# A change to a kernel

A Trainium2 kernel in Tile. Each change is traced through the code before it is run; then its result is given, and at the end why.

## The inputs

From the reference program:

~~~python
D_MODEL = 1024
BATCH = 1
SEQ = 128
DEPTH = 2
DEC_BATCH = 1
DEC_SEQ = 512
PAST_LEN = 128
GRID_W = 64
FNET_GROUPS = 4
FNET_GDIM = 64
FNET_WIDTH = FNET_GROUPS * FNET_GDIM
RET_HEADS = 6
RET_DK = 64
RET_DV = 64
HG_HEADS = 6
HG_DK = 64
HG_DV = 64
RET_WIDTH = RET_HEADS * RET_DV
HG_WIDTH = HG_HEADS * HG_DV
MIX_WIDTH = FNET_WIDTH + RET_WIDTH + HG_WIDTH
IN_SIZES = (FNET_WIDTH,
            RET_HEADS * RET_DK, RET_HEADS * RET_DK, RET_WIDTH, RET_WIDTH,
            HG_HEADS * HG_DK, HG_HEADS * HG_DK, HG_HEADS * HG_DK, HG_WIDTH, HG_WIDTH)
IN_WIDTH = sum(IN_SIZES)
D_FF = -(-(8 * D_MODEL) // (3 * 256)) * 256
CHUNK = 64
ROPE_BASE = 10000.0
LN_EPS = 1e-5
N_MOD = 6
ALPHA = (2 * DEPTH) ** 0.25
BETA = (8 * DEPTH) ** -0.25
kernel_name = "hybrid_fnet_retnet_hgrn2_diffusion_step"
_drawn_inputs = setup_inputs
def setup_inputs(seed: int = 0) -> dict:
    key = jax.random.key(seed)
    ks = jax.random.split(key, 17)
    f32 = jnp.float32
    def nrm(k, shape, s):
        return s * jax.random.normal(k, shape, f32)
    base_decay = np.log(-np.log(1.0 - 2.0 ** (-5.0 - np.arange(RET_HEADS))))
    return {
        "x_prompt": nrm(ks[0], (BATCH, SEQ, D_MODEL), 1.0),
        "x_sample": nrm(ks[1], (DEC_BATCH, DEC_SEQ, D_MODEL), 1.0),
        "c": nrm(ks[2], (DEC_BATCH, D_MODEL), 1.0),
        "state_ret": nrm(ks[3], (DEC_BATCH, DEPTH, 2, RET_HEADS, RET_DK, RET_DV), 0.5),
        "state_hgrn": nrm(ks[4], (DEC_BATCH, DEPTH, 2, HG_HEADS, HG_DK, HG_DV), 0.5),
        "c_ctx": nrm(ks[5], (D_MODEL,), 1.0),
        "w_mod": nrm(ks[6], (DEPTH, D_MODEL, N_MOD * D_MODEL), 0.5 * D_MODEL ** -0.5),
        "b_mod": nrm(ks[7], (DEPTH, N_MOD * D_MODEL), 0.02),
        "w_in": nrm(ks[8], (DEPTH, D_MODEL, IN_WIDTH), D_MODEL ** -0.5),
        "w_out": nrm(ks[9], (DEPTH, MIX_WIDTH, D_MODEL), BETA * MIX_WIDTH ** -0.5),
        "ret_log_decay": jnp.asarray(base_decay, f32) + nrm(ks[10], (DEPTH, 2, RET_HEADS), 0.05),
        "hg_lower_bound": nrm(ks[11], (2, DEPTH, HG_HEADS * HG_DK), 1.0),
        "ln_g": 1.0 + nrm(ks[12], (DEPTH, 2, D_MODEL), 0.02),
        "ln_b": nrm(ks[13], (DEPTH, 2, D_MODEL), 0.02),
        "w_gate": nrm(ks[14], (DEPTH, D_MODEL, D_FF), D_MODEL ** -0.5),
        "w_up": nrm(ks[15], (DEPTH, D_MODEL, D_FF), D_MODEL ** -0.5),
        "w_down": nrm(ks[16], (DEPTH, D_FF, D_MODEL), BETA * D_FF ** -0.5),
    }
def setup_inputs(seed=0):
    import zlib
    import numpy as np
    out = dict(_drawn_inputs(seed))
    spreads = {}
    factors = {'state_ret': 7.103, 'state_hgrn': 169.257}
    for name, (base, spread) in spreads.items():
        noise = np.random.default_rng([zlib.crc32(name.encode()), seed]).standard_normal(out[name].shape)
        drawn = base * np.exp(spread * noise) if base else spread * noise
        out[name] = __import__('jax').numpy.asarray(drawn.astype(out[name].dtype))
    for name, factor in factors.items():
        out[name] = (out[name] * factor).astype(out[name].dtype)
    return out
~~~

## The kernel

This version passes the check below. Parts that the changes do not touch are left out, as marked.

~~~python
from collections import deque
from contextlib import ExitStack
import concourse.bass as bass
import concourse.tile as tile
from concourse import mybir
from concourse._compat import with_exitstack
F32 = mybir.dt.float32
F32R = mybir.dt.float32r
BF16 = mybir.dt.bfloat16
U8 = mybir.dt.uint8
AF = mybir.ActivationFunctionType
ALU = mybir.AluOpType
L = 2
D = 1024
T = 640
NK = 8
NFF = 22
GROUPS = (((0, 4), (4, 4), (8, 4), (12, 4), (16, 6)), ((0, 6), (6, 5), (11, 5), (16, 6)))
ALPHA = float((2 * L) ** 0.25)
EPS = 1e-5
P = dict(pf=(0,), hf=0, hf4=2, vr0=1.0, vr=3.0, ew=5, lm=3, beg=12.0, dve=7.9, pace0=2.8, pace1=3.3, pace2=2.9, r=6.5, b=6.5, lev=2.4, v=6.1, hn=2.9, mixm=6.0, co=3.5, rco=4.0, rcs=3.0, norm=3.0)
HALVES = ((0, 256), (256, 384))
HH = (slice(0, 512), slice(512, 1024))
SWAP16 = [i ^ 16 for i in range(32)]
def pick(t2, p0, p1, off, dims):
    b = t2[p0:p1, 0:1]
    return bass.AP(b.tensor, b.offset + off, [list(list(b.ap)[0])] + [list(d) for d in dims])
class Slots:
    def __init__(self):
        self.rings, self.idle, self.held, self.size, self.n = {}, {}, {}, {}, 0
    def add(self, pool, kind, size, n, own=False):
        for i in range(n):
            self.rings[self.n] = (pool.ring(size, name=f"{kind}_{i}"), own)
            self.idle.setdefault(kind, deque()).append((self.n, self.n))
            self.n += 1
        self.size[kind] = size // 4
    def drop(self, *kinds):
        for kind in kinds:
            self.idle[kind] = deque(e for e in self.idle[kind] if not self.rings[e[1]][1])
    def lasting(self, kind):
        return [e for e in self.idle[kind] if not self.rings[e[1]][1]]
    def move(self, kind, to):
        e = self.lasting(kind)[0]
        self.idle[kind].remove(e)
        self.idle.setdefault(to, deque()).append(e)
        self.size[to] = self.size[kind]
    def view(self, kind, i, name, shape, dt):
        t = self.rings[i][0].tile([128, self.size[kind]], dt, name=name)
        n = 1
        for d in shape[1:]:
            n *= d
        v = t[:, 0:n]
        if len(shape) > 2:
            ax = "abcd"[:len(shape) - 1]
            v = v.rearrange(f"p ({' '.join(ax)}) -> p {' '.join(ax)}", **dict(zip(ax, shape[1:])))
        self.held[id(v)] = (kind, i, v)
        return v
    def get(self, kind, name, shape, dt=F32):
        assert self.idle[kind], f"no {kind} for {name}: {[n for n in self.names(kind)]}"
        return self.view(kind, self.idle[kind].popleft()[1], name, shape, dt)
    def names(self, kind):
        return [str(v.tensor.name) for k, i, v in self.held.values() if k == kind]
    def again(self, t, name, shape, dt=F32):
        kind, i, _ = self.held.pop(id(t))
        return self.view(kind, i, name, shape, dt)
    def rot(self, kind, name, shape, dt=F32):
        i = self.idle[kind].popleft()[1]
        self.idle[kind].append((self.n, i))
        v = self.view(kind, i, name, shape, dt)
        del self.held[id(v)]
        return v
    def free(self, *tiles):
        for t in tiles:
            kind, i, _ = self.held.pop(id(t))
            self.n += 1
            self.idle[kind].append((self.n, i))
    def oldest(self, kinds):
        return min((k for k in kinds if self.idle.get(k)), key=lambda k: self.idle[k][0])
    def can(self, **need):
        return all(sum(len(self.idle.get(c, ())) for c in (("wh", "vh") if k == "W" else (k,))) >= (n() if callable(n) else n)
                   for k, n in need.items())
class Order:
    def __init__(self):
        self.now = 0.0
        self.threads = []
    def pe(self, us):
        self.now += us
    def start(self, gen):
        self.threads.append([gen, 0.0, None])
# ... lines 90 to 103 left out
    def due(self, most=6):
        while most > 0 and self.step():
            most -= 1
    def finish(self):
        while self.threads:
            if not self.step():
                t = [th[1] for th in self.threads if th[1] > self.now]
                assert t, "threads wait for each other"
                self.now = min(t)
class Kernel:
    def __init__(self, ctx, tc, a, outs):
        self.tc, self.nc, self.a, self.outs = tc, tc.nc, a, outs
        nc = tc.nc
        PS = bass.MemoryType.PSUM
        self.const = ctx.enter_context(tc.tile_pool(name="const", bufs=1))
        self.wp = ctx.enter_context(tc.tile_pool(name="wp", bufs=1))
        self.actp = ctx.enter_context(tc.tile_pool(name="actp", bufs=1))
        self.psp = ctx.enter_context(tc.tile_pool(name="psp", bufs=8, space=PS))
        dram = ctx.enter_context(tc.tile_pool(name="dram", bufs=1, space=bass.MemoryType.DRAM))
        self.mem = Slots()
        self.get, self.free, self.can = self.mem.get, self.mem.free, self.mem.can
        self.mem.add(self.wp, "wr", 4096, 2)
        self.mem.add(self.wp, "wh", 4096, 4)
        self.mem.add(self.wp, "wl", 4096, 4)
        self.mem.add(self.actp, "ax", 4 * T, 16)
        self.mem.add(self.actp, "m4", 4096, 8)
        self.xd = dram.tile([T, D], F32, name="xd")
        self.gd = dram.tile([L, 2, 2, D], F32, name="gd")
        c = self.const
        def load(name, shape, eng=nc.gpsimd):
            t = c.tile(list(shape), F32, name=name)
            eng.dma_start(t, a[name])
            return t
        self.cvec = load("cvec", [128, NK, 2], nc.sync)
        self.ident = load("ident", [128, 128], nc.scalar)
        self.bmf = load("bmf", [128, L, 6, NK], nc.scalar)
        self.bonesr = c.tile([128, 128], F32R, name="bonesr")
        nc.gpsimd.dma_start(self.bonesr, a["bones"])
        self.bones = self.bonesr.bitcast(F32)
        self.lda = load("lda", [128, L, 2, 6])
        self.ldc = load("ldc", [128, L, 3, 2])
        self.hlb = load("hlb", [128, 2, 2, 3])
        self.mhalf = c.tile([128, 1], F32, name="mhalf")
        nc.vector.memset(self.mhalf, -0.5)
        self.epsc = c.tile([128, 1], F32, name="epsc")
        nc.vector.memset(self.epsc, EPS)
        self.jb = c.tile([128, 512], BF16, name="jb")
        self.modV = c.tile([128, L, 6, 2, NK], F32, name="modV")
    def ps(self, name):
        return self.psp.tile([128, 512], F32, tag="ps", name=name, bufs=8)
    def ax(self, name, dt=F32R):
        return self.get("ax", name, (128, T), dt)
    def hts(self, name):
        return [self.actp.tile([128, NK, T], F32R, tag=f"hT{i}", name=f"{name}{i}", bufs=1) for i in range(2)]
    def split(self, raw, hi, lo, eng=None):
        self.nc.scalar.copy(hi, raw)
        (eng or self.nc.vector).tensor_tensor(lo, raw, hi.bitcast(F32), ALU.subtract)
    def loadw(self, src, kind=None, eng=None):
        kind = kind or self.mem.oldest(("wh", "vh"))[0]
        raw = self.mem.rot("wr", "wraw", (128, 1024))
        self.nc.sync.dma_start(raw, src)
        hi, lo = self.get(kind + "h", "whi", (128, 1024), F32R), self.get(kind + "l", "wlo", (128, 1024), F32R)
        self.split(raw, hi, lo, eng)
        return hi, lo
    def mm3(self, out, lh, ll, rh, rl, first, last):
        mm = self.nc.tensor.matmul
        mm(out, lh, rh, start=first, stop=False)
        mm(out, lh, rl, start=False, stop=False)
        mm(out, ll, rh, start=False, stop=last)
    def fm_half(self, w, hT, h, name):
        ps = self.ps(name)
        c0, n = HALVES[h]
        for k in range(NK):
            ks = slice(k * 128, (k + 1) * 128)
            self.mm3(ps[:, :n], w[0][:, ks], w[1][:, ks], hT[0][:, k, c0:c0 + n], hT[1][:, k, c0:c0 + n],
                     k == 0, k == NK - 1)
        return ps
    def silu_c(self, rp):
        nc = self.nc
        cvec = self.cvec
        cs = rp.tile([128, NK, 32], F32, name="cs")
        nc.vector.memset(cs, 0.0)
        csg = rp.tile([128, NK, 2], F32, name="csg")
        nc.scalar.activation(out=csg, in_=cvec, func=AF.Sigmoid)
        nc.vector.tensor_tensor(cs[:, :, 0:2], csg, cvec, ALU.mult)
        return cs
    def modulation0_k(self, ps, cs, wm, k):
        for j in range(4):
            c0 = 512 * (k % 2) + 128 * j
            self.nc.tensor.matmul(ps[32 * j:32 * j + 32, 0:128], cs[:, k, :], wm[:, c0:c0 + 128],
                                  start=(k == 0), stop=(k == NK - 1), tile_position=(0, 32 * j))
    def modulation0_rows(self, rp, ps):
        rows = rp.tile([128, 128], F32, tag="mrows", name="mrows", bufs=2)
        self.nc.vector.tensor_copy(rows, ps[:, 0:128])
        return rows
    def modulation0(self, rows, q):
        nc = self.nc
        pt = self.ps("modpt")
        nc.tensor.transpose(pt[:, 0:128], rows, self.ident)
        ks = slice(2 * q, 2 * q + 2)
        for w in range(2):
            src = pt[:, 0:128].rearrange("p (w b s) -> p w s b", w=2, b=2)[:, w, 0:2, :]
            nc.vector.tensor_tensor(self.modV[:, 0, w, :, ks], src,
                                    self.bmf[:, 0, w, ks].unsqueeze(1).to_broadcast([128, 2, 2]), ALU.add)
        v = self.modV[:, 0, 1, :, ks]
        nc.vector.tensor_scalar(v, v, 1.0, None, ALU.add)
    def modulation(self, l, which, pace, dve):
        nc = self.nc
        keep = self.tc.keep_in_program_order
        again = self.mem.again
        yield lambda: self.can(ax=5)
        csb = [self.get("ax", "csb", (128, 512)) for _ in range(2)]
        wts = deque(self.get("ax", "wm", (128, 512)) for _ in range(3))
        acc = self.const.tile([128, 6, 2, 2, NK], F32, name="acc", tag="acc", bufs=1)
        ahead, tails = deque(), deque()
        def load(h, n, k):
            wt = again(wts.popleft(), "wm", (128, 512))
            wts.append(wt)
            r0 = (which[n] * NK + k) * 128
            keep(nc.sync.dma_start(wt, self.a["w_modT"][l, r0:r0 + 128, h * 512:(h + 1) * 512]))
            ahead.append((h, n, k, wt))
        def finish_tails(left):
            while len(tails) > left:
                t, d = tails.popleft()
                keep(nc.scalar.activation(out=t, in_=t, func=AF.Copy, accum_out=d))
        for h in range(2):
            for s in range(2):
                csb[s] = again(csb[s], "csb", (128, 512))
                nc.sync.dma_start(csb[s], self.a["crow"][s, h * 512:(h + 1) * 512].unsqueeze(0).to_broadcast([128, 512]))
                j = again(wts.popleft(), "junk", (128, 512))
                wts.append(j)
                nc.scalar.activation(out=j, in_=csb[s], func=AF.Sigmoid)
                nc.vector.tensor_tensor(csb[s], csb[s], j, ALU.mult)
                yield -pace
            pieces = deque((h, n, k) for n in range(len(which)) for k in range(NK))
            load(*pieces.popleft())
            while ahead:
                if pieces:
                    load(*pieces.popleft())
                yield -pace
                _, n, k, wt = ahead.popleft()
                d = [acc[:, n, h, s, k:k + 1] for s in range(2)]
                keep(nc.vector.scalar_tensor_tensor(self.jb, wt, 1.0, csb[0], ALU.mult, ALU.mult, accum_out=d[0]))
                if dve:
                    nc.vector.scalar_tensor_tensor(self.jb, wt, 1.0, csb[1], ALU.mult, ALU.mult, accum_out=d[1])
                else:
                    nc.gpsimd.tensor_tensor(wt, wt, csb[1], ALU.mult)
                    tails.append((wt, d[1]))
                    finish_tails(1)
            finish_tails(0)
        for n, w in enumerate(which):
            v = self.modV[:, l, w]
            nc.vector.tensor_tensor(v, acc[:, n, 0], acc[:, n, 1], ALU.add)
            nc.vector.tensor_tensor(v, v, self.bmf[:, l, w].unsqueeze(1).to_broadcast([128, 2, NK]), ALU.add)
            if w in (1, 4):
                nc.vector.tensor_scalar(v, v, 1.0, None, ALU.add)
            if w in (2, 5):
                nc.gpsimd.dma_start(self.gd[l, w // 3].rearrange("s (k f) -> f (s k)", f=128),
                                    v.rearrange("p s k -> p (s k)"))
        self.free(*csb, *wts)
        self.mark(("mod", l, which[-1]))
    def ln_rs(self, sp, st):
        nc = self.nc
        ag = sp.tile([128, 2], F32, tag="bnag", name="bnag", bufs=2)
        nc.vector.bn_aggr(ag, st)
        ve = sp.tile([128, 1], F32, tag="bnve", name="bnve", bufs=2)
        nc.gpsimd.tensor_scalar(ve, ag[:, 1:2], EPS, None, ALU.add)
        rs = sp.tile([128, 1], F32, tag="bnrs", name="bnrs", bufs=2)
        nc.gpsimd.tensor_tensor(rs, ve, self.mhalf, ALU.pow)
        return ag, rs
    def ln_scale(self, sp, st):
        ag, rs = self.ln_rs(sp, st)
        nm = sp.tile([128, 1], F32, tag="bnnm", name="bnnm", bufs=2)
        self.nc.vector.tensor_scalar(nm, ag[:, 0:1], rs, -1.0, ALU.mult, ALU.mult)
        return rs, nm
    def stats(self, sp):
        return sp.tile([128, 2, 6], F32, tag="bnst", name="bnst", bufs=4)
    def norm(self, sp, x, st):
        nc = self.nc
        rs, nm = self.ln_scale(sp, st)
        xn = sp.tile([128, D], F32, tag="y", name="xn", bufs=2)
        for h in range(2):
            nc.scalar.activation(out=xn[:, HH[h]], in_=x[:, HH[h]], func=AF.Identity, scale=rs, bias=nm)
        return xn
    def norm_T(self, sp, l, which, t, xn, hT, fast, parts=((0, 4), (4, 4))):
        nc = self.nc
        s = 1 if t == 4 else 0
        for k0, n in parts:
# ... lines 292 to 295 left out
            hf = sp.tile([128, n, 128], F32, tag="hf", name="hf", bufs=2)
# ... lines 297 to 306 left out
            (nc.vector if fast else nc.gpsimd).tensor_tensor(hT[1][:, k0:k0 + n, t * 128:(t + 1) * 128], hf,
                                                             hs.bitcast(F32), ALU.subtract)
    def unit(self, fn, needs=(), us=2.6, mem=None):
        self.units.append((fn, tuple(needs), us, mem or {}))
    def have(self, *keys):
        return all(self.at.get(k, 1e18) <= self.o.now for k in keys)
    def mark(self, key, us=0.0):
        self.at[key] = self.o.now + us
    def run_units(self, ahead=6):
        o = self.o
        while self.units:
            o.due()
            for i, (fn, needs, us, mem) in enumerate(self.units[:ahead]):
                if self.have(*needs) and self.can(**mem):
                    del self.units[i]
                    fn()
                    o.pe(us)
                    break
            else:
                if not o.step():
                    o.now += 0.25
                    assert o.now < 1e5, ("no unit gets ready", self.units[0][1:], {k: len(v) for k, v in self.mem.idle.items()})
    def tm_weights(self, l, g):
        return [self.loadw(self.a["w_tm"][l, g, j]) for j in range(2)]
    def tm_part(self, ps, t, ws, hT, half):
        for k in range(4 * half, 4 * half + 4):
            wh, wl = ws[half]
            ks = slice((k % 4) * 256, (k % 4 + 1) * 256)
            ts = slice(t * 128, (t + 1) * 128)
            self.mm3(ps[:, 0:256], hT[0][:, k, ts], hT[1][:, k, ts], wh[:, ks], wl[:, ks], k == 0, k == NK - 1)
    def tm_unit(self, l, g, t, ws, hT):
        ps = self.ps("tps")
        for half in range(2):
            self.tm_part(ps, t, ws, hT, half)
        if g == 3:
            self.mark(("V", l, g, t), P["v"])
            self.nc.scalar.copy(self.Us[:, t, :] if t < 4 else self.Up, ps[:, 0:256])
        else:
            self.tm_out(l, g, t, ps, 2)
    def tm_out(self, l, g, t, ps, n):
        self.mark(("V", l, g, t), P["v"])
        for j in range(n):
            i = 2 * g + j
            dst = (self.VH[i] if i < 3 else self.VR[i - 3])[:, t, :]
            (self.nc.scalar.copy if j % 2 else self.nc.vector.tensor_copy)(dst, ps[:, j * 128:(j + 1) * 128])
    def tm_part0(self, ps, t, w, hT, q):
        ts = slice(t * 128, (t + 1) * 128)
        for k in (2 * q, 2 * q + 1):
            ks = slice((k % 2) * 512, (k % 2 + 1) * 512)
            self.mm3(ps, hT[0][:, k, ts], hT[1][:, k, ts], w[0][:, ks], w[1][:, ks], k == 0, k == NK - 1)
    def v_tiles(self, names):
        return [self.get("ax", n, (128, 5, 128)) for n in names]
    def tm_units(self, l, g, hT, needs=()):
        ws = {}
        def one(t):
            if g not in ws:
                ws[g] = self.tm_weights(l, g)
            self.tm_unit(l, g, t, ws[g], hT)
            if t == 4:
                for w in ws[g]:
                    self.free(*w)
        for t in range(5):
            self.unit(lambda t=t: one(t), [("hT", l, t)] + list(needs), 2.6, {"W": 2} if t == 0 else None)
    def mixers(self, l, hT, mp):
        nc, a, o = self.nc, self.a, self.o
        self.mp = mp
        wa = a["w_fm"][l]
        mem = self.mem
        mem.add(mp, "m4", 4096, 4, True)
        mem.add(mp, "m3", 3072, 6, True)
        mem.add(mp, "m2", 2048, 8, True)
        self.raws, self.mix = [None] * 6, [None] * NK
        mskf = self.m4("mskf", (128, 7, 128))
        nc.sync.dma_start(mskf, a["masks"])
        self.msk = mp.tile([128, 7, 128], U8, name="msk")
        nc.vector.tensor_copy(self.msk, mskf)
        self.free(mskf)
        self.forget_bounds(l)
        self.PF, self.PK = self.m3("PF", (128, 2, 3, 128)), self.m3("PK", (128, 2, 3, 128))
        self.Pq = self.m2("Pq", (128, 3, 128))
        self.Us, self.Up = self.m4("Us", (128, 4, 256)), self.m2("Up", (128, 256))
        self.hg = {}
        if l == 0:
            o.start(self.modulation(0, (2, 3, 4), P["pace0"], True))
        w = {}
        def half(i, h, name, us):
            if h == 0:
                w[i] = self.loadw(wa[i])
            ps = self.fm_half(w[i], hT, h, name)
            if h:
                self.free(*w[i])
            return ps
        hn = [[("hT", l, 0), ("hT", l, 1)], [("hT", l, 2), ("hT", l, 3), ("hT", l, 4)]]
        def b_unit(c, i, h):
            ps = half(3 * c + i, h, f"p{i}", 0)
            if i == 0 and h == 0:
                self.hg[c] = (self.m4("F", (128, 2, 512)), self.m4("K", (128, 2, 512)), self.m2("q"))
            F, K, q = self.hg[c]
            cols = slice(h * 256, (h + 1) * 256)
            if i < 2:
                parts = [(ps[:, 0:256], F[:, 1 - i, cols], K[:, i, cols])]
                if h:
                    parts.append((ps[:, 256:384], self.PF[:, 1 - i, c, :], self.PK[:, i, c, :]))
                for src, f, k in parts:
                    nc.scalar.activation(out=f, in_=src, func=AF.Sigmoid)
                    nc.scalar.activation(out=k, in_=src, func=AF.Sigmoid, scale=-1.0)
                if h and l > 0:
                    om, lb = self.om[:, i, c:c + 1], self.lb[:, i, c:c + 1]
                    for f in (F[:, 1 - i, :], self.PF[:, 1 - i, c, :]):
# ... lines 416 to 418 left out
            else:
# ... lines 420 to 422 left out
                if h:
                    self.mark(("B", c), P["b"])
        def r_unit(c, i, h):
            ps = half(9 + 2 * c + i, h, "prq", 0)
            sc = 1.0 if i == 0 else 0.125
            if h == 0:
                if c == 0 and i == 0:
                    self.decays(l)
                    self.RP = [self.get("ax", n, (128, 5, 128)) for n in ("rqP", "rkP")]
                self.rqk[c, i] = self.m2("rx")
            x = self.rqk[c, i]
            nc.scalar.activation(out=x[:, h * 256:(h + 1) * 256], in_=ps[:, 0:256], func=AF.Copy, scale=sc)
            if h:
# ... lines 436 to 442 left out
                if i:
                    self.mark(("R", c), P["r"])
                if i and c == 2:
                    self.free(self.rope)
        def e_unit(i, h):
# ... lines 448 to 463 left out
        def add(fn, n, *args, needs=(), mem=({}, {})):
            def run(h):
                fn(*args, h)
                self.mark(("u", l, fn, *args, h))
            first = []
            if n > 1 and args != (0, 0):
                c, i = args
                first = [("u", l, fn, c, i - 1, 1) if i else ("u", l, fn, c - 1, n - 1, 1)]
            for h in range(2):
                self.unit(lambda h=h: run(h), hn[h] + list(needs) + (first if h == 0 else [("u", l, fn, *args, 0)]),
                          2.6 if h == 0 else 3.9, dict(mem[h], W=1) if h == 0 else mem[h])
# ... lines 475 to 487 left out
        def early_weights():
            for n, k in enumerate(self.korder):
                i = max(0, n - 2)
                yield lambda: ("u", l, e_unit, min(P["ew"] + i, 5), 0) in self.at and self.can(W=2 if n < 7 else 1)
                self.wo[k] = self.loadw(a["w_out"][l, k * 128:(k + 1) * 128, :])
        def more_room():
            yield lambda: self.have(("Hdone",), ("Rdone",), ("Fdone",))
            for _ in range(4):
                yield lambda: len(mem.lasting("m4")) >= 2
                mem.move("m4", "vh")
                mem.move("m4", "vl")
# ... lines 499 to 513 left out
    def m4(self, name, shape=(128, 1024), dt=F32):
        return self.get("m4", name, shape, dt)
    def m3(self, name, shape=(128, 768), dt=F32):
        return self.get("m3", name, shape, dt)
    def m2(self, name, shape=(128, 512), dt=F32):
        return self.get("m2", name, shape, dt)
    def forget_bounds(self, l):
# ... lines 521 to 523 left out
        mxv = mp.tile([128, 2, 3], F32, name="mxv")
        nc.vector.tensor_tensor(mxv, hlb[:, :, 0, :], hlb[:, :, 1, :], ALU.max)
        ex = mp.tile([128, 2, 2, 3], F32, name="ex")
# ... lines 527 to 529 left out
        sm = mp.tile([128, 2, 3], F32, name="sm")
# ... lines 531 to 534 left out
        self.lb = mp.tile([128, 2, 3], F32, name="lbv")
        nc.vector.tensor_tensor(self.lb, ex[:, :, 0, :], ex[:, :, 1, :], ALU.add)
        nc.vector.tensor_tensor(self.lb, self.lb, ex[:, :, 0, :], ALU.subtract)
        self.om = mp.tile([128, 2, 3], F32, name="om")
        nc.vector.tensor_scalar(self.om, self.lb, -1.0, 1.0, ALU.mult, ALU.add)
    def decays(self, l):
# ... lines 541 to 543 left out
        ct_ = mp.tile([128, 2], F32, name="ctab")
# ... lines 545 to 547 left out
        ea = mp.tile([128, 2, 6], F32, name="ea")
        nc.scalar.activation(out=ea, in_=self.lda[:, l], func=AF.Exp)
        nc.vector.tensor_scalar(ea, ea, -1.0, None, ALU.mult)
        ec = mp.tile([128, 3, 2], F32, name="ec")
        nc.scalar.activation(out=ec, in_=self.ldc[:, l], func=AF.Exp)
        nc.vector.tensor_scalar(ec, ec, -1.0, None, ALU.mult)
        self.gam = mp.tile([128, 3, 2], F32, name="gam")
        nc.scalar.activation(out=self.gam, in_=ec, func=AF.Exp, scale=128.0)
        self.zt = mp.tile([128, 2, 6], F32, name="zt")
# ... lines 557 to 563 left out
        DT = self.DT = self.m3("DT", (128, 6, 128))
# ... lines 565 to 598 left out
    def new_states(self, l, kind, ct):
        S = self.m4("S", (128, 2, 4, 128))
        self.nc.gpsimd.memset(S, 0.0)
        self.nc.sync.dma_start(S[:, :, 0, :], self.a["s0"][l, kind, ct])
        if kind == 0:
            self.center(S[:, :, 0, :], S[:, :, 0, :], 4)
        return S
# ... lines 606 to 632 left out
    def center(self, out, x, n):
        nc = self.nc
        m = self.mp.tile([128, 8], F32, tag="cmean", name="cmean", bufs=1)[:, 0:n]
        xv, ov = (v.rearrange("p a (h v) -> p a h v", h=2) for v in (x, out))
        m4 = m.rearrange("p (a h) -> p a h", h=2)
        nc.vector.tensor_reduce(m4, xv, axis=mybir.AxisListType.X, op=ALU.add)
        nc.vector.scalar_tensor_tensor(ov, m4.unsqueeze(3).to_broadcast([128, n // 2, 2, 64]), -1.0 / 64, xv,
                                       ALU.mult, ALU.add)
    def hgrn(self, l, ct):
# ... lines 642 to 646 left out
        if ct is None:
            bases = (self.PF, self.PK, self.Pq)
            F, K = (t.rearrange("p d c w -> p d (c w)") for t in (self.PF, self.PK))
# ... lines 650 to 654 left out
        W = nu * 128
# ... lines 656 to 659 left out
        AT = self.m4("AT", (128, 2, nu, 128))
# ... lines 661 to 664 left out
        def composite(lev):
            s = 1 << lev
            C = self.mem.again(Cs.popleft(), "C", (128, W))
            Cs.append(C)
            nc.scalar.copy(pick(C, 0, 128, 0, [[2 * s, W // s // 2], [s, 2], [1, s]]),
                           pick(Kf, 0, 128, 0, [[2 * s, W // s // 2], [W + s, 2], [1, s]]))
            return C
        C = composite(0)
# ... lines 673 to 683 left out
        S = None
        for lev in range(7):
# ... lines 686 to 700 left out
            if lev < 6:
                C = composite(lev + 1)
# ... lines 703 to 715 left out
            if lev == 4 and ct is not None:
                yield lambda: self.can(m4=1)
                S = self.new_states(l, 1, ct)
# ... lines 719 to 724 left out
        KT = self.m3("KT", (128, 2, 3, 128))
# ... lines 726 to 743 left out
    def prompt_v(self, c):
        t, i = self.RP[c // 2], 3 + c % 2
        return t[:, i:i + 1, :]
    def retention(self, l, ct):
# ... lines 748 to 767 left out
        KT = self.m3("KT", (128, 2, 3, 128))
# ... lines 769 to 776 left out
        AT = self.m4("AT", (128, 2, nu, 128))
# ... lines 778 to 784 left out
        if ct is not None:
# ... lines 786 to 791 left out
            S = self.new_states(l, 0, ct)
            V = self.VR[ct]
# ... lines 794 to 809 left out
    def head_norms(self, l, kind):
# ... lines 811 to 814 left out
        HV = ((0, 320), (320, 320))
# ... lines 816 to 843 left out
    def fourier(self, l):
        nc, a, mp = self.nc, self.a, self.mp
        yield lambda: self.have(*(("V", l, 3, t) for t in range(5))) and self.can(m4=3, m3=3, ax=2)
        U = self.Us
# ... lines 848 to 910 left out
    def feed(self, l, fp):
        nc, a, o = self.nc, self.a, self.o
        korder, wo = self.korder, self.wo
        xr = fp.tile([128, 5, D], F32, name="xr")
        for t in range(5):
            nc.sync.dma_start(xr[:, t, :], (a["x"] if l == 0 else self.xd)[t * 128:(t + 1) * 128, :])
        def pin(ins, late):
            if late:
                self.tc.keep_in_program_order(ins)
        def gates(g):
            r = []
            for s in range(2):
                gt = fp.tile([128, D], F32, tag="gate", name="gate", bufs=2)
                pin(nc.sync.dma_start(gt, self.gd[l, g, s, :].unsqueeze(0).to_broadcast([128, D])), g)
                r.append(gt)
            return r
        def lnpar(i):
            r = []
            for nm in ("ln_g", "ln_b"):
                v = fp.tile([128, D], F32, tag=nm, name=nm)
                pin(nc.sync.dma_start(v, a[nm][l, i, :].unsqueeze(0).to_broadcast([128, D])), i)
                r.append(v)
            return r
        def residual(t, h, ps, g, first, st=None):
            x, gt = xr[:, t, HH[h]], g[1 if t == 4 else 0]
            nc.vector.tensor_tensor(ps, ps, gt[:, HH[h]], ALU.mult)
            if first:
                nc.vector.scalar_tensor_tensor(x, x, ALPHA, ps, ALU.mult, ALU.add)
            else:
                nc.vector.tensor_tensor(x, x, ps, ALU.add)
            if st is not None:
                nc.vector.bn_stats(st[:, h, :], x)
        def post(t, x, st, par, key, which, hT, dst):
# ... lines 944 to 946 left out
            y = fp.tile([128, D], F32, tag="y", name="y", bufs=2)
            mu = fp.tile([128, 1], F32, tag="bnmu", name="bnmu", bufs=2)
# ... lines 949 to 952 left out
            for h in range(2):
# ... lines 954 to 956 left out
                elif fast:
                    nc.sync.dma_start(dst[:, HH[h]], x[:, HH[h]])
            if dst is not None and not (hT is None and fast):
                nc.gpsimd.dma_start(dst, x)
            if hT is None:
                return
            xn = self.norm(fp, x, st)
            begin = max(o.now, self.dve)
            self.dve = begin + P["dve"]
            def later():
                yield begin + P["beg"] - o.now
                for part in ((0, 4), (4, 4)):
                    with self.tc.high_priority(offset=2000):
                        self.norm_T(fp, key[1], which, t, xn, hT, fast, (part,))
                    o.pe(0.45)
                    if not fast and part[0] == 0:
                        yield 0.1
                self.mark(key, P["norm"])
            o.start(later())
        g1 = gates(0)
# ... lines 977 to 979 left out
        def o_unit(t, hs):
            ps = {h: self.ps("ops") for h in hs}
            ts = slice(t * 128, (t + 1) * 128)
            for n, k in enumerate(korder):
                for h in hs:
                    self.mm3(ps[h], self.mix[k][0][:, ts], self.mix[k][1][:, ts], wo[k][0][:, HH[h]], wo[k][1][:, HH[h]],
                             n == 0, n == NK - 1)
            o.pe(5.2 * len(hs))
            if t == 4:
                for k in korder:
                    self.free(*wo[k], *self.mix[k])
            with self.tc.high_priority(offset=2000):
                if 0 in hs:
                    sts[t] = self.stats(fp)
                for h in hs:
                    residual(t, h, ps[h], g1, True, sts[t])
                if 1 in hs:
                    post(t, xr[:, t, :], sts[t], par0, ("h2", l, t), 3, h2, None)
        mixed = [("mix", l, k) for k in range(NK)]
        for t in range(5):
            for hs in ((0, 1),) if t in (0, 4) else ((0,), (1,)):
                self.unit(lambda t=t, hs=hs: o_unit(t, hs), mixed if t == 0 else (), 0.0)
        self.run_units()
        g2 = []
        par1 = []
        def later_modulation():
            yield lambda: ("gu", 0, P["lm"]) in self.at
            yield from self.modulation(0, (5,), P["pace1"], False)
            yield from self.modulation(1, range(6), P["pace2"], False)
        if l == 0:
            o.start(later_modulation())
        hT = self.hts("hT") if l < L - 1 else None
        acts, wd, sgs, wgu = {}, {}, {}, {}
        hn = [[("h2", l, 0), ("h2", l, 1)], [("h2", l, 2), ("h2", l, 3), ("h2", l, 4)]]
        def gu_unit(f, h):
            if f not in wgu:
                wgu[f] = (self.loadw(a["w_gate"][l, f]), self.loadw(a["w_up"][l, f], eng=nc.gpsimd if f in P["pf"] else None))
                sgs[f] = fp.tile([128, T], F32, tag="sg", name="sg", bufs=1)
            c0, n = HALVES[h]
            pg = self.fm_half(wgu[f][0], h2, h, "pg")
            pu = self.fm_half(wgu[f][1], h2, h, "pu")
            self.mark(("gu", l, f))
            sg = sgs[f][:, c0:c0 + n]
            nc.scalar.activation(out=sg, in_=pg[:, :n], func=AF.Sigmoid)
            nc.vector.tensor_tensor(sg, sg, pg[:, :n], ALU.mult)
            nc.vector.tensor_tensor(sg, sg, pu[:, :n], ALU.mult)
            if h:
                for w in wgu.pop(f):
                    self.free(*w)
                acts[f] = (self.ax("ah"), self.ax("al"))
                self.split(sgs[f], *acts[f])
                wd[f] = self.loadw(a["w_down"][l, f * 128:(f + 1) * 128, :])
        def d_unit(gi, t, hs):
            f0, n = GROUPS[l][gi]
            if not g2:
                g2.extend(gates(1))
                par1.extend(lnpar(1))
            ps = {h: self.ps("dps") for h in hs}
            ts = slice(t * 128, (t + 1) * 128)
            for f in range(f0, f0 + n):
                for h in hs:
                    self.mm3(ps[h], acts[f][0][:, ts], acts[f][1][:, ts], wd[f][0][:, HH[h]], wd[f][1][:, HH[h]],
                             f == f0, f == f0 + n - 1)
            o.pe(0.65 * n * len(hs))
            if t == 4 and 1 in hs:
                for f in range(f0, f0 + n):
                    self.free(*wd.pop(f), *acts.pop(f))
            final = gi == len(GROUPS[l]) - 1
            with self.tc.high_priority(offset=2000 if final else 0):
                if final and 0 in hs:
                    sts[t] = self.stats(fp)
                for h in hs:
                    residual(t, h, ps[h], g2, gi == 0, sts[t] if final else None)
                if final and 1 in hs:
                    last(t, xr[:, t, :], sts[t])
        def last(t, x, st):
            if l < L - 1:
                post(t, x, st, par1, ("hT", l + 1, t), 0, hT, self.xd[t * 128:(t + 1) * 128, :])
            else:
                post(t, x, st, par1, None, 0, None,
                     self.outs["ys"][t * 128:(t + 1) * 128, :] if t < 4 else self.outs["yp"])
        for gi, (f0, n) in enumerate(GROUPS[l]):
            for f in range(f0, f0 + n):
                for h in range(2):
                    self.unit(lambda f=f, h=h: gu_unit(f, h), hn[h] + ([("gu", l, f)] if h else []), 5.2 if h == 0 else 7.8,
                              {"W": 2} if h == 0 else {"ax": 2})
            if gi < len(GROUPS[l]) - 1:
                for t in range(5):
                    self.unit(lambda gi=gi, t=t: d_unit(gi, t, (0, 1)), [("mod", 0, 5)] if l == 0 else (), 0.0)
                self.run_units(ahead=4 if gi == 0 else 1)
        self.run_units(ahead=1)
        gi = len(GROUPS[l]) - 1
        if l < L - 1:
            self.VH, self.VR = self.v_tiles(("VH0", "VH1", "VH2")), self.v_tiles(("VR0",))
        for t in range(5):
            for hs in ((0, 1),) if t == 0 else ((0,), (1,)):
                self.unit(lambda t=t, hs=hs: d_unit(gi, t, hs), (), 0.0)
        if l < L - 1:
            ws, left = {}, {0: 5, 1: 5}
            def tm2(g, t):
                if g not in ws:
                    ws[g] = self.tm_weights(l + 1, g)
                    self.mark(("tm2", g))
                self.tm_unit(l + 1, g, t, ws[g], hT)
                left[g] -= 1
                if not left[g]:
                    for w in ws[g]:
                        self.free(*w)
            for g in range(2):
                for t in range(5):
                    self.unit(lambda g=g, t=t: tm2(g, t), [("hT", l + 1, t)] + ([("tm2", g)] if t else []),
                              2.6, {"W": 2} if t == 0 else None)
        self.run_units(ahead=10)
        o.finish()
        for kind in ("vh", "vl"):
# ... lines 1095 to 1098 left out
def trunk(ctx: ExitStack, tc: tile.TileContext, a, outs):
    ctx.enter_context(tc.manual_schedule(engines={mybir.EngineType.PE}))
    K = Kernel(ctx, tc, a, outs)
    nc = tc.nc
    K.o, K.units, K.at, K.dve, K.kv = Order(), [], {}, 0.0, nc.gpsimd
    hT = K.hts("hT")
    with tc.tile_pool(name="ini", bufs=1) as ip:
        K.VH, K.VR = K.v_tiles(("VH0", "VH1", "VH2")), K.v_tiles(("VR0",))
        cs = K.silu_c(ip)
        for kind in ("vh", "vh", "vl", "vl"):
            K.mem.move("m4", kind)
        xts, wms, ws = [], [], []
        wmem = deque(K.get("m4", "wm", (128, 1024)) for _ in range(4))
        def load_x(*ts):
            for t in ts:
                xt = ip.tile([128, D], F32, tag="x0", name="x0", bufs=5)
                nc.sync.dma_start(xt, a["x"][t * 128:(t + 1) * 128, :])
                xts.append(xt)
        load_x(*range(5))
        for q in range(4):
            for kp in range(4):
                if kp % 2:
                    w = K.mem.again(wmem.popleft(), "wm", (128, 1024)) if q > 1 else wmem.popleft()
                    wmem.append(w)
                else:
                    w = ip.tile([128, 1024], F32, tag="wm", name="wm", bufs=4)
                nc.sync.dma_start(w, a["w_mod0"][q, kp])
                wms.append(w)
            ws.append(K.loadw(a["w_tm0"][q], "wwvv"[q]))
        for t in range(5):
            st = K.stats(ip)
# ... lines 1130 to 1135 left out
        def weights(q, *ks):
            if mps[q] is None:
                mps[q] = K.ps("modps")
            for k in ks:
                K.modulation0_k(mps[q], cs, wms[4 * q + k // 2], k)
        def norm(t, q):
            K.norm_T(ip, 0, 0, t, xts[t], hT, t % 2 == 0, ((2 * q, 2),))
        def part(t, q):
            if q == 0:
                pss[t] = K.ps("tps")
            K.tm_part0(pss[t], t, ws[q], hT, q)
            if q == 3:
                K.tm_out(0, 0, t, pss[t], 4)
                K.mark(("V", 0, 1, t), P["v"])
# ... lines 1150 to 1172 left out
    for l in range(L):
        K.VR += K.v_tiles(("VR1", "VR2"))
        with tc.tile_pool(name=f"M{l}", bufs=1) as mp:
            K.mixers(l, hT, mp)
        with tc.tile_pool(name=f"F{l}", bufs=1) as fp:
            hT = K.feed(l, fp)
def _tables():
    import numpy as np
    f = np.float32
    def r12(v):
        v = np.ascontiguousarray(v, f)
        b = v.view(np.uint32)
        b = (b + np.uint32(0x7FF) + ((b >> np.uint32(12)) & np.uint32(1))) & np.uint32(0xFFFFF000)
        return b.view(f)
    t = {}
    t["ident"] = np.eye(128, dtype=f)
    t["bones"] = np.kron(np.eye(2), np.full((64, 64), 1.0 / 64)).astype(f)
    i = np.arange(128)
    rel = i[None, :] - i[:, None]
    t["rtab"] = np.stack([np.maximum(rel, 0), np.maximum(-rel, 0), np.tile(i + 1, (128, 1)), np.tile(128 - i, (128, 1))],
                         1).astype(f)
    t["ctab"] = np.stack([127 - i, i], 1).astype(f)
    m = []
    for lev in range(7):
        b = i >> lev
        m.append((b[:, None] != b[None, :]) & ((b >> 1)[:, None] == (b >> 1)[None, :]))
    t["masks"] = np.stack(m, 1).astype(f)
    inv = np.power(f(10000.0), -np.arange(0, 32, 2, dtype=f) / f(32)).astype(f)
# ... lines 1201 to 1206 left out
    def two_parts(v):
        v = v.astype(f)
        h = r12(v)
        return np.stack([h, v - h])
    dft = np.zeros((2, 2, 128, 2, 512), f)
    tt, kk = np.arange(256), np.arange(256)
    for par in range(2):
        w = 2 * np.pi * ((tt[:, None] * (2 * kk + par)[None, :]) % 512) / 512
        m = np.concatenate([np.cos(w), np.sin(w)], 1) / np.sqrt(512.0)
        dft[par] = two_parts(m.reshape(2, 128, 512).transpose(1, 0, 2))
    t["dft"] = dft
    w = 2 * np.pi * ((i[:, None] * i[None, :]) % 128) / 128
    t["dftp"] = (np.concatenate([np.cos(w), np.sin(w)], 1) / np.sqrt(128.0)).astype(f)
    n = np.arange(64)
    w = 2 * np.pi * ((n[:, None] * n[None, :]) % 64) / 64
    c64 = np.stack([np.kron(np.eye(2), np.cos(w) / 8), np.kron(np.eye(2), -np.sin(w) / 8)], 1).astype(f)
    t["c64"] = c64
    t["c64r"] = np.ascontiguousarray(two_parts(c64).transpose(1, 0, 2, 3))
    return t
def _arrange(x_prompt, x_sample, c, state_ret, state_hgrn, c_ctx, w_mod, b_mod, w_in, w_out,
             ret_log_decay, hg_lower_bound, ln_g, ln_b, w_gate, w_up, w_down):
    import numpy as np
    def n(v):
        return np.asarray(v)
    r = dict(_tables())
    r["x"] = np.concatenate([n(x_sample)[0], n(x_prompt)[0]], 0)
    r["cvec"] = np.stack([n(c)[0], n(c_ctx)], -1).reshape(8, 128, 2).transpose(1, 0, 2)
    r["crow"] = np.stack([n(c)[0], n(c_ctx)])
    r["w_mod0"] = n(w_mod)[0, :, :2 * D].reshape(4, 2, 128, 2, 4, 256).transpose(4, 0, 2, 1, 3, 5).reshape(4, 4, 128, 1024)
    r["w_modT"] = n(w_mod).transpose(0, 2, 1)
    r["bmf"] = n(b_mod).reshape(L, 6, NK, 128).transpose(3, 0, 1, 2)
    w = n(w_in).reshape(L, 8, 128, 3712)
    o_uf, o_rq, o_rk, o_rv, o_rg, o_hq, o_ff, o_fb, o_hi, o_hg = (
        0, 256, 640, 1024, 1408, 1792, 2176, 2560, 2944, 3328)
    tiles = []
    for ct in range(3):
        tiles += [o_ff + 128 * ct, o_fb + 128 * ct, o_hq + 128 * ct]
    for ct in range(3):
        tiles += [o_rq + 128 * ct, o_rk + 128 * ct]
    tiles += [o_hg + 128 * ct for ct in range(3)] + [o_rg + 128 * ct for ct in range(3)]
    r["w_fm"] = np.stack([w[:, :, :, o:o + 128].transpose(0, 2, 1, 3).reshape(L, 128, 1024) for o in tiles], 1)
    tm = np.concatenate([w[..., o_hi:o_hi + 384], w[..., o_rv:o_rv + 384], w[..., 0:256]], -1)
    r["w_tm"] = tm.reshape(L, 2, 4, 128, 4, 256).transpose(0, 4, 1, 3, 2, 5).reshape(L, 4, 2, 128, 1024)
    r["w_tm0"] = tm[0, :, :, :512].reshape(4, 2, 128, 512).transpose(0, 2, 1, 3).reshape(4, 128, 1024)
    r["w_out"] = n(w_out)
    for k, v in (("w_gate", w_gate), ("w_up", w_up)):
        r[k] = n(v).reshape(L, 8, 128, NFF, 128).transpose(0, 3, 2, 1, 4).reshape(L, NFF, 128, 1024)
    r["w_down"] = n(w_down)
    ld = n(ret_log_decay)
    r["lda"] = np.broadcast_to(ld[None], (128, L, 2, 6))
    r["ldc"] = np.repeat(ld.reshape(L, 2, 3, 2).transpose(3, 0, 2, 1), 64, axis=0)
    r["hlb"] = n(hg_lower_bound).reshape(2, L, 3, 128).transpose(3, 0, 1, 2)
    r["ln_g"], r["ln_b"] = n(ln_g), n(ln_b)
    s0 = np.zeros((L, 2, 3, 128, 2, 128), np.float32)
    for i, st in enumerate((n(state_ret)[0], n(state_hgrn)[0])):
        v = st.reshape(L, 2, 3, 2, 64, 64)
        for hh in range(2):
            s0[:, i, :, 64 * hh:64 * hh + 64, :, 64 * hh:64 * hh + 64] = v[:, :, :, hh].transpose(0, 2, 3, 1, 4)
    r["s0"] = s0
    return {k: np.ascontiguousarray(v) for k, v in r.items()}
_OUTS = {"yp": (128, D), "ys": (512, D), "sr": (L, 2, 6, 64, 64), "sh": (L, 2, 6, 64, 64)}
def kernel(**inputs):
    import concourse.bacc as _bacc
    import numpy as _np
    from concourse.bass_utils import run_bass_kernel_spmd as _run
    nc = _bacc.Bacc("TRN2", target_bir_lowering=False, num_devices=1)
    arrays, args, outs = {}, {}, {}
    for k, v in _arrange(**inputs).items():
        arrays[f"in_{k}"] = v
        args[k] = nc.dram_tensor(f"in_{k}", v.shape, mybir.dt.from_np(v.dtype), kind="ExternalInput").ap()
    for k, s in _OUTS.items():
        outs[k] = nc.dram_tensor(f"out_{k}", s, F32, kind="ExternalOutput").ap()
# ... lines 1279 to 1281 left out
    shapes = {"yp": (1, 128, D), "ys": (1, 512, D), "sr": (1, L, 2, 6, 64, 64), "sh": (1, L, 2, 6, 64, 64)}
    return tuple(_np.asarray(r[f"out_{k}"]).reshape(shapes[k]) for k in ("yp", "ys", "sr", "sh"))
~~~

## The check

Each version is built for the chip and then run in the instruction-level simulator with its race detector on. The run must end, and the outputs must be finite and agree with the reference within bounds. A version can fail by a data race, a semaphore race, a deadlock, NaN or inf, wrong values, a read of memory that it has not written, or a refusal by the build. The simulator fills memory that was never written with NaN and refuses most reads of bytes that still belong to an earlier tile. Tile gives a tile its slot at its first write; tiles of one tag take their slots in the order in which the code first writes them, while other ready work may be reordered; a deadlock over slots is found when the kernel is built.

## Change 1, to the kernel above

~~~diff
--- before.py
+++ after.py
@@ -18,7 +18,7 @@
 GROUPS = (((0, 4), (4, 4), (8, 4), (12, 4), (16, 6)), ((0, 6), (6, 5), (11, 5), (16, 6)))
 ALPHA = float((2 * L) ** 0.25)
 EPS = 1e-5
-P = dict(pf=(0,), hf=0, hf4=2, vr0=1.0, vr=3.0, ew=5, lm=3, beg=12.0, dve=7.9, pace0=2.8, pace1=3.3, pace2=2.9, r=6.5, b=6.5, lev=2.4, v=6.1, hn=2.9, mixm=6.0, co=3.5, rco=4.0, rcs=3.0, norm=3.0)
+P = dict(pf=(0,), hf=0, hf4=2, vr0=1.0, vr=3.0, ew=5, lm=3, beg=12.0, dve=7.9, pace0=3.4, pace2=3.6, r=6.5, b=6.5, lev=2.4, v=6.1, hn=2.9, mixm=6.0, co=3.5, rco=4.0, rcs=3.0, norm=3.0)
 HALVES = ((0, 256), (256, 384))
 HH = (slice(0, 512), slice(512, 1024))
 SWAP16 = [i ^ 16 for i in range(32)]
@@ -181,7 +181,8 @@
     def silu_c(self, rp):
         nc = self.nc
         cvec = self.cvec
-        cs = rp.tile([128, NK, 32], F32, name="cs")
+        self.cmem = self.get("ax", "cs", (128, 640))
+        cs = self.cs = self.cmem[:, 0:32 * NK].rearrange("p (k s) -> p k s", s=32)
         nc.vector.memset(cs, 0.0)
         csg = rp.tile([128, NK, 2], F32, name="csg")
         nc.scalar.activation(out=csg, in_=cvec, func=AF.Sigmoid)
@@ -207,6 +208,51 @@
                                     self.bmf[:, 0, w, ks].unsqueeze(1).to_broadcast([128, 2, 2]), ALU.add)
         v = self.modV[:, 0, 1, :, ks]
         nc.vector.tensor_scalar(v, v, 1.0, None, ALU.add)
+    def modulation_pe(self, l, which, pace):
+        nc = self.nc
+        keep = self.tc.keep_in_program_order
+        again = self.mem.again
+        yield lambda: self.can(ax=4)
+        slots = deque(self.get("ax", "wm", (128, 512)) for _ in range(4))
+        pieces = deque((w, h, k) for w in which for h in range(2) for k in range(NK))
+        ahead = deque()
+        def load():
+            w, h, k = pieces.popleft()
+            wt = again(slots.popleft(), "wm", (128, 512))
+            slots.append(wt)
+            keep(nc.sync.dma_start(wt, self.a["w_modn"][2 * (w - 2) + h, k]))
+            ahead.append((w, h, k, wt))
+        for _ in range(3):
+            load()
+        while ahead:
+            yield -pace
+            w, h, k, wt = ahead.popleft()
+            if k == 0:
+                ps = self.ps("modps")
+            for j in range(4):
+                nc.tensor.matmul(ps[32 * j:32 * j + 32, 0:128], self.cs[:, k, :], wt[:, 128 * j:128 * j + 128],
+                                 start=(k == 0), stop=(k == NK - 1), tile_position=(0, 32 * j))
+            self.o.pe(0.3)
+            if pieces:
+                load()
+            if k < NK - 1:
+                continue
+            rows = self.cmem[:, 256 + 128 * h:384 + 128 * h]
+            nc.vector.tensor_copy(rows, ps[:, 0:128])
+            yield -1.5
+            pt = self.ps("modpt")
+            nc.tensor.transpose(pt[:, 0:128], rows, self.ident)
+            self.o.pe(0.11)
+            v = self.modV[:, l, w, :, 4 * h:4 * h + 4]
+            nc.vector.tensor_tensor(v, pt[:, 0:128].rearrange("p (j s) -> p s j", j=4)[:, 0:2, :],
+                                    self.bmf[:, l, w, 4 * h:4 * h + 4].unsqueeze(1).to_broadcast([128, 2, 4]), ALU.add)
+            if w in (1, 4):
+                nc.vector.tensor_scalar(v, v, 1.0, None, ALU.add)
+            if w in (2, 5) and h:
+                nc.gpsimd.dma_start(self.gd[l, w // 3].rearrange("s (k f) -> f (s k)", f=128),
+                                    self.modV[:, l, w].rearrange("p s k -> p (s k)"))
+        self.free(*slots, self.cmem)
+        self.mark(("mod", l, which[-1]))
     def modulation(self, l, which, pace, dve):
         nc = self.nc
         keep = self.tc.keep_in_program_order
@@ -220,7 +266,7 @@
             wt = again(wts.popleft(), "wm", (128, 512))
             wts.append(wt)
             r0 = (which[n] * NK + k) * 128
-            keep(nc.sync.dma_start(wt, self.a["w_modT"][l, r0:r0 + 128, h * 512:(h + 1) * 512]))
+            keep(nc.sync.dma_start(wt, self.a["w_modT"][r0:r0 + 128, h * 512:(h + 1) * 512]))
             ahead.append((h, n, k, wt))
         def finish_tails(left):
             while len(tails) > left:
@@ -387,7 +433,7 @@
         self.Us, self.Up = self.m4("Us", (128, 4, 256)), self.m2("Up", (128, 256))
         self.hg = {}
         if l == 0:
-            o.start(self.modulation(0, (2, 3, 4), P["pace0"], True))
+            o.start(self.modulation_pe(0, (2, 3, 4, 5), P["pace0"]))
         w = {}
         def half(i, h, name, us):
             if h == 0:
@@ -1004,10 +1050,8 @@
         par1 = []
         def later_modulation():
             yield lambda: ("gu", 0, P["lm"]) in self.at
-            yield from self.modulation(0, (5,), P["pace1"], False)
-            yield from self.modulation(1, range(6), P["pace2"], False)
-        if l == 0:
-            o.start(later_modulation())
+            yield from self.modulation(1, range(5) if l == 0 else (5,), P["pace2"], False)
+        o.start(later_modulation())
         hT = self.hts("hT") if l < L - 1 else None
         acts, wd, sgs, wgu = {}, {}, {}, {}
         hn = [[("h2", l, 0), ("h2", l, 1)], [("h2", l, 2), ("h2", l, 3), ("h2", l, 4)]]
@@ -1065,7 +1109,7 @@
                               {"W": 2} if h == 0 else {"ax": 2})
             if gi < len(GROUPS[l]) - 1:
                 for t in range(5):
-                    self.unit(lambda gi=gi, t=t: d_unit(gi, t, (0, 1)), [("mod", 0, 5)] if l == 0 else (), 0.0)
+                    self.unit(lambda gi=gi, t=t: d_unit(gi, t, (0, 1)), [("mod", l, 5)], 0.0)
                 self.run_units(ahead=4 if gi == 0 else 1)
         self.run_units(ahead=1)
         gi = len(GROUPS[l]) - 1
@@ -1233,7 +1277,8 @@
     r["cvec"] = np.stack([n(c)[0], n(c_ctx)], -1).reshape(8, 128, 2).transpose(1, 0, 2)
     r["crow"] = np.stack([n(c)[0], n(c_ctx)])
     r["w_mod0"] = n(w_mod)[0, :, :2 * D].reshape(4, 2, 128, 2, 4, 256).transpose(4, 0, 2, 1, 3, 5).reshape(4, 4, 128, 1024)
-    r["w_modT"] = n(w_mod).transpose(0, 2, 1)
+    r["w_modn"] = n(w_mod)[0, :, 2 * D:].reshape(NK, 128, NK, 512).transpose(2, 0, 1, 3)
+    r["w_modT"] = n(w_mod)[1].T
     r["bmf"] = n(b_mod).reshape(L, 6, NK, 128).transpose(3, 0, 1, 2)
     w = n(w_in).reshape(L, 8, 128, 3712)
     o_uf, o_rq, o_rk, o_rv, o_rg, o_hq, o_ff, o_fb, o_hi, o_hg = (
~~~

### Trace

1. The hunks in order.
 - `P`: `pace0` 3.4, `pace2` 3.6, `pace1` dropped.
 - `silu_c`: `cs` becomes a view of an `ax` slot, `self.cmem` (640 fp32 words).
 - New `modulation_pe`: four `ax` slots, `ps` tiles `modps` and `modpt`, rows in `cmem`, writes to `modV` and `gd`, reads of `w_modn`.
 - `modulation`: `w_modT` loses its layer index.
 - `mixers`: starts `modulation_pe(0, (2,3,4,5))`.
 - `feed`: layer 1's modulation is split into `range(5)` at l=0 and `(5,)` at l=1.
 - The `d_unit` need becomes `("mod", l, 5)`.
 - `_arrange`: adds `w_modn` and cuts `w_modT` to layer 1.

2. `P`: does a printed line still read `pace1`? Its only printed reader, `modulation(0, (5,), P["pace1"], False)`, is removed.

3. `cmem` layout. `ax` has size 4*640 bytes, so `view` gives 640 words and `(128, 640)` takes all of them. `cs` uses columns 0..255 as (8, 32). The rows use 256..383 for h=0 and 384..511 for h=1. Nothing overlaps. `memset(cs, 0.0)` covers columns 0..255, then columns s=0,1 of each k are overwritten, so the 32-column stationary operand is fully written. Each rows region is written on 128 partitions by `tensor_copy` before the transpose reads it.

4. Lifetime of `cmem`. Previously `cs` died with pool `ini`; an `ax` slot survives that pool. `held` is keyed by the id of the returned view, and `self.cmem` is that very object, so `self.free(*slots, self.cmem)` finds it. The next tile on that ring waits for the accesses of this one.

5. Weight indices. `w_mod[0,:,2048:]` is (1024, 4096); `reshape(8,128,8,512).transpose(2,0,1,3)` gives [chunk, k, 128, 512]. First trip: w=2, h=0, chunk 0. Middle: w=4, h=1, chunk 5. Last: w=5, h=1, chunk 7, k=7. All are in range. Row k*128+p agrees with `cvec`, which is `reshape(8,128,2).transpose(1,0,2)`.

6. Output mapping. Matmul j puts feature h*512+128j+f at row 32j+s, column f. The transpose puts it at partition f, column 32j+s. `"p (j s) -> p s j"` with j=4 leaves s=32, and `[:, 0:2, :]` gives [128,2,4], matching `modV[:, l, w, :, 4h:4h+4]` with k index 4h+j. The bias broadcast is also [128,2,4]. The +1 is applied once per half for w=4. The `gd` write happens at h=1, after both halves, in the unchanged form.

7. Accumulation. Do the four column groups clear each other's bits? The Trainium skill's PSUM page says that a `first_mm` clears the bank only in the quadrants it writes; j selects separate quadrants 32j..32j+31. The group stays open over seven yields, but `modps` owns its bank while it lives. Closed.

8. Slot rotation of `wm`. Loads 0,1,2 use slots 0,1,2; piece 0's matmuls are emitted, then load 3 takes slot 3; after piece 1, load 4 takes slot 0, whose piece 0 reads are already emitted. The last piece, number 127, uses slot 3. Over these slots the in-order sync DMA waits for earlier PE work, and PE waits for earlier loads.

9. Can a long-lived `modps` deadlock the eight `ps` slots? PE is scheduled in program order, so more than seven other live tiles before k=7 would block. The printed unit users hold few: `fm_half` one, `tm_unit` one, `o_unit` at most two. Other tiles can reuse any free slot: `trunk` already keeps five `tps` and `modps` live over many other allocations. What `hgrn`, `retention` and `fourier` hold across yields is left out, so this remains a residual risk rather than a finding.

10. `ax` count in `mixers`. Four V/VR tiles, `cmem`, then VR1 and VR2 make 7; `can(ax=4)` then takes four: 11. Previously six plus five, also 11. `RP` brings it to 13. The hold is longer: 128 pieces... correction: four w times two h times eight k is 64 pieces, so load 4 still uses slot 0 and the last piece is 63, again slot 3. The time is about 64*3.4 + 8*1.5 = 230 us against about 146 before. The thread needs nothing from other threads once started, so a guarded wait for `ax` ends. Some guards are in omitted lines.

11. Is `modV[0,3..4]` or `gd[0,0]` read before the thread writes it? `gates(0)` is traced at the start of `feed`. w=2 completes after about 57 us, earlier than the old end of thread; w=4 completes at about 172 us. The feature units alone in `mixers` cost 21*6.5 = 136 us, with the V groups and mixers on top. The end of `mixers` is left out, so a final drain cannot be confirmed. Sixteen hi/lo `mix` tiles of width 640 would need all 16 `ax` slots, which also suggests the thread has freed its own by then. No failure follows.

12. l=0 `feed`: `("mod", 0, 5)` is marked by the new thread, so group 0's `d_unit` may now become ready sooner. Could it run before `gu_unit(3, 1)`, with `acts[3]` missing? `run_units` scans from the front. Four act pairs use 8 `ax`, the later modulation 5: 13 of 16. The front `gu` units therefore are not refused for `ax`. Three `wd` plus one `gu` pair take 5 W of 8. They go first.

13. Is layer 1's `range(5)` done before `norm_T` writes the new `hT`? The last group has six pairs, 12 `ax`; with 5 held only 11 remain, so the sixth `gu` half waits until the thread frees its five, after its `modV` writes. The final `d_unit`s follow with `ahead=1`. The order closes by slot count. After that, 12 + 4 = 16 also fits the V tiles.

14. l=1: `(5,)` starts at once, as `("gu", 0, 3)` is already in `at`. Five pairs plus 5 is 15; pair six waits for the thread. `d_unit`s in the window need `("mod", 1, 5)`, marked after the free, and the front `gu` is scanned first. `gates(1)` is traced in the first `d_unit`, after the `gd[1,1]` write. `w_modT` rows reach 6*1024, matching `w_mod[1].T`. `acc` is reallocated on its tag after its earlier reads.

15. Is another key lost? `("mod",0,4)` and an early `("mod",1,5)` are no longer marked; every printed need uses `("mod", l, 5)`. Omitted lines cannot be checked.

16. Weighing: indices, layout, accumulation and gates all close. The riskiest new access is the `modps` group held across yields on the shared `ps` tag; its bank is owned by that live tile and `start=(k == 0)` clears only its own quadrants. Remaining doubts lie in omitted holders of PSUM or `ax`, which would show as a deadlock or a build assertion. The forecast is a pass.

Verdict before the run: it passes the check (chance of passing: 77 in 100).

### Result

The version passed the check.

## Why change 1 passed

A near version was refused by the build:

~~~text
ValueError: Not enough space for pool "M0" with 51.125 kb per partition, max_allocated=0 in MemoryType.SB. There was 49.625 kb per partition left
  Pool allocated at kernel.py:1218
  line 1324, in kernel: trunk(tc, args, outs)
~~~

From that version to this one:

~~~diff
--- before.py
+++ after.py
@@ -182,5 +182,6 @@
         nc = self.nc
         cvec = self.cvec
-        cs = self.cs = self.const.tile([128, NK, 32], F32, name="cs")
+        self.cmem = self.get("ax", "cs", (128, 640))
+        cs = self.cs = self.cmem[:, 0:32 * NK].rearrange("p (k s) -> p k s", s=32)
         nc.vector.memset(cs, 0.0)
         csg = rp.tile([128, NK, 2], F32, name="csg")
@@ -212,6 +213,6 @@
         keep = self.tc.keep_in_program_order
         again = self.mem.again
-        yield lambda: self.can(ax=5)
-        slots = deque(self.get("ax", "wm", (128, 512)) for _ in range(5))
+        yield lambda: self.can(ax=4)
+        slots = deque(self.get("ax", "wm", (128, 512)) for _ in range(4))
         pieces = deque((w, h, k) for w in which for h in range(2) for k in range(NK))
         ahead = deque()
@@ -222,5 +223,5 @@
             keep(nc.sync.dma_start(wt, self.a["w_modn"][2 * (w - 2) + h, k]))
             ahead.append((w, h, k, wt))
-        for _ in range(4):
+        for _ in range(3):
             load()
         while ahead:
@@ -237,5 +238,5 @@
             if k < NK - 1:
                 continue
-            rows = self.const.tile([128, 128], F32, tag="mrows", name="mrows", bufs=2)
+            rows = self.cmem[:, 256 + 128 * h:384 + 128 * h]
             nc.vector.tensor_copy(rows, ps[:, 0:128])
             yield -1.5
@@ -251,5 +252,5 @@
                 nc.gpsimd.dma_start(self.gd[l, w // 3].rearrange("s (k f) -> f (s k)", f=128),
                                     self.modV[:, l, w].rearrange("p s k -> p (s k)"))
-        self.free(*slots)
+        self.free(*slots, self.cmem)
         self.mark(("mod", l, which[-1]))
     def modulation(self, l, which, pace, dve):
~~~

The easiest break is SBUF space. `const` stays open while `M0` is opened, so a byte added to it is taken from the room left for `M0`.

The new thread needs `cs` after the `ini` pool has closed, and it needs row buffers. The near version put both in `const`: `self.const.tile([128, NK, 32], F32, name="cs")` takes 8*32*4 = 1024 bytes per partition. The `mrows` tag with `bufs=2` takes 2*128*4 = 1024 bytes. Together that is 2 KiB.

The message, which decides the case, says that `M0` needed 51.125 KiB with 49.625 left, so it was 1.5 KiB short. Without those 2 KiB, 51.625 KiB is left and 0.5 KiB is spare.

This version places both in one existing slot: `self.cmem = self.get("ax", "cs", (128, 640))`. The view `self.cmem[:, 0:32 * NK]` uses columns 0 to 255, and `rows = self.cmem[:, 256 + 128 * h:384 + 128 * h]` uses 256 to 511 of 640. No pool grows. `cs` also leaves `ini`.

The cost is one of 16 `ax` slots. With four V/VR tiles, VR1 and VR2, and four `wm` tiles, 11 are held. The old modulation gave 6 + 5 = 11.

On a chip. No chip run of this version is shown, and a pass in the simulator leaves that open.

The trace in hindsight. The forecast was right, but the trace never examined pool space, where the near version failed. Step 3 found the deciding layout without drawing that conclusion, and step 10 showed that the slot count does not rise.

Step 8's "number 127" is false; there are 4*2*8 = 64 pieces, so the last is 63, as step 10 corrects.

Step 13's "The final `d_unit`s follow with `ahead=1`" is false. The last group's `gu` units run under `ahead=1`; the final `d_unit`s run under `run_units(ahead=10)`.

Steps 9, 10, 11 and 15 leaned on left-out lines, and step 11's remark on 16 `mix` tiles was a guess. The pass settles the doubts about build-time deadlock and `ax` shortage for this build only.

To carry over. When a change makes a buffer outlive its short-lived pool, check which open pool now pays for its bytes and whether the later pools still fit; a view of an existing slot adds no bytes, but its slot count and column ranges must be checked.
